# Hybrid SSD, gated linear attention, cross-attention and feed-forward transformer block

A Trainium2 kernel in Tile, and a series of changes to it. Each change is traced through the code, then its result is given.

The kernel runs one transformer block on 1024 tokens: norms, the `w_in` projection, an SSD branch, a gated linear attention branch, cross-attention and a feed-forward part. Most large products go through `Unit` or a like scheme, which forms each 2 × 2 block product from seven products whose fp32 operands are split into float32r high and low parts and summed in PSUM banks, mostly of the tag `acc`. Finished quadrants are queued in `posts`, and `settle` later runs the post that activates, stores or combines them. Python generators, advanced by `run`, interleave side work such as `ssd_prep`, `gla_prep` and `conv` with the steps of a `group`. Intermediates travel through DRAM tiles such as `sz_d`, SBUF slots are shared by key (14 in `op`, 4 in `aux`), and Tile orders all engines from the recorded reads, writes and slot releases.

## The inputs

The reference program's inputs, by name, type and shape:

~~~text
x: float32 [1, 1024, 1024]
mem: float32 [1, 256, 1024]
norm_mix: float32 [1, 1024]
w_in: float32 [1, 1024, 7712]
ssd_conv_w: float32 [1, 4, 1, 1536]
ssd_conv_b: float32 [1, 1536]
ssd_dt_bias: float32 [1, 16]
ssd_A_log: float32 [1, 16]
ssd_D: float32 [1, 16]
ssd_norm: float32 [1, 1024]
gla_w_a2: float32 [1, 16, 512]
gla_b_a: float32 [1, 512]
gla_norm: float32 [1, 256]
w_up_ssd: float32 [1, 1024, 1024]
w_up_gla: float32 [1, 1024, 1024]
w_o: float32 [1, 1024, 1024]
norm_xattn: float32 [1, 1024]
norm_mem: float32 [1, 1024]
w_xq: float32 [1, 1024, 1024]
w_xkv: float32 [1, 1024, 2048]
w_xo: float32 [1, 1024, 1024]
norm_ffn: float32 [1, 1024]
w_ffn_in: float32 [1, 1024, 5632]
w_ffn_out: float32 [1, 2816, 1024]
norm_final: float32 [1024]
~~~

## The kernel

This version passes the check below. Parts that the changes do not touch are left out, as marked.

~~~python
import math
from contextlib import ExitStack
import concourse.bass as bass
import concourse.tile as tile
from concourse import mybir
from concourse._compat import with_exitstack
from concourse.masks import make_identity
F32 = mybir.dt.float32
F32R = mybir.dt.float32r
I32 = mybir.dt.int32
AF = mybir.ActivationFunctionType
ALU = mybir.AluOpType
AX = mybir.AxisListType
P = 128
TOK = 1024
D = 1024
NB = D // P
HALF = TOK // 2
MEM = 256
EPS = 1e-6
Z0, XBC0, DT0, Q0, K0, V0, R0, A0, GS0, GG0 = 0, 1024, 2560, 2576, 3088, 3600, 4624, 5648, 5664, 6688
D_FF = 2816
KP = D_FF // 256
CH = 128
NCH = TOK // CH
NH = 16
GH = 8
TAU = 16.0
XSC = 256 ** -0.5
QSC = 128 ** -0.5
PRIO = 1000
AHEAD = 200
CHAIN = ("B11", "B21", "T1", "B22", "T2", "T3", "T4")
SPACED = ("B11", "T2", "T1", "B21", "T3", "B22", "T4")
class Tensor:
    def __init__(s, e, now):
        s.e, s.now = e, now
    def matmul(s, o, x, y, **kw):
        s.now[0] += math.prod(y.shape[1:]) / 2400 * (1 if y.dtype == F32R else 4)
        return s.e.matmul(o, x, y, **kw)
    def transpose(s, o, x, i):
        s.now[0] += x.shape[0] / 600
        return s.e.transpose(o, x, i)
class Meter:
    def __init__(s, e, now, fixed, each):
        s.e, s.now, s.fixed, s.each, s.t = e, now, fixed, each, 0.0
    def after(s, ap):
        return max(s.t, s.now[0]) + s.fixed + s.each * math.prod(ap.shape[1:])
    def __getattr__(s, name):
        f = getattr(s.e, name)
        def call(*a, **kw):
            s.t = s.after(kw["out"] if "out" in kw else a[0])
            return f(*a, **kw)
        return call
@with_exitstack
def block_kernel(ctx: ExitStack, tc: tile.TileContext, t: dict, out: bass.AP):
    nc = tc.nc
    now = [0.0]
    PE, ACT, SP = Tensor(nc.tensor, now), nc.scalar, nc.sync
    DVE, POOL = Meter(nc.vector, now, 0.06, 1.04e-3), Meter(nc.gpsimd, now, 0.08, 2.25e-3)
    def either(ap, slack=0.0):
        return POOL if POOL.after(ap) - slack < DVE.after(ap) else DVE
    def pool(name, bufs=1, space=None, stack=None):
        kw = {"reuse_waits": "tile"} if space is None else {"space": space}
        return (stack or ctx).enter_context(tc.tile_pool(name=name, bufs=bufs, **kw))
# ... lines 66 to 69 left out
    def dram(name, *shape):
        return dr.tile(list(shape), F32, name=name, tag=name)
# ... lines 72 to 90 left out
    def acc():
        return ps.tile([P, 512], F32, name="acc", tag="acc", bufs=4)
    def bank(dt=F32):
        return ps.tile([P, 512], dt, name="bank", tag="bank", bufs=4)
    add = lambda e, o, a, b: e.tensor_tensor(o, a, b, ALU.add)
    sub = lambda e, o, a, b: e.tensor_tensor(o, a, b, ALU.subtract)
    mul = lambda e, o, a, b: e.tensor_tensor(o, a, b, ALU.mult)
    ahead = lambda: tc.high_priority(offset=AHEAD)
    ALL = slice(0, HALF)
    half = lambda j: slice(j * HALF, (j + 1) * HALF)
    opst, auxst = ExitStack(), ExitStack()
    slots = {}
    def open_slots(key, n, stack):
        slots[key] = (pool(f"sl{len(slots)}{key}", n, stack=stack), n)
    def slot(key, shape=(P, 2, TOK), dt=F32, name="sl"):
        pl, n = slots[key]
        return pl.tile(list(shape), dt, name=name, tag="sl", bufs=n)
    open_slots("op", 14, opst)
    open_slots("aux", 4, auxst)
    sums = {"aux": pool("sa0", 2, stack=auxst)}
    st_early = ExitStack()
    ep = pool("early", 1, stack=st_early)
    st1 = ExitStack()
    vp = pool("vp", 1, stack=st1)
    rbc = vp.tile([P, TOK], F32, name="rbc")
    st0 = ExitStack()
    stg = pool("stg", 3, stack=st0)
    mt = slot("op", name="mt")
    for a in range(2):
        SP.dma_start(mt[:, a], t["mem"][a * P:(a + 1) * P, :])
    ident = cp.tile([P, P], F32, name="ident")
    make_identity(nc, ident)
    triu = cp.tile([P, P], F32, name="triu")
    ones = cp.tile([P, P], F32, name="ones")
    POOL.memset(ones, 1.0)
    POOL.affine_select(out=triu, in_=ones, pattern=[[1, P]], compare_op=ALU.is_ge, fill=0.0, base=0,
                       channel_multiplier=-1)
    mhalf = cp.tile([P, 8], F32, name="mhalf")
    POOL.memset(mhalf, -0.5)
    gcol, at = {}, 0
    cols = cp.tile([P, 2, 112], F32, name="cols")
    def load_rows(which, aps):
        rows = stg.tile([P, P], F32, name="rows", tag="rows", bufs=2)
        at = 0
        for name, ap in aps:
            n = math.prod(ap.shape) // P
            SP.dma_start(rows[at:at + n, :], ap.rearrange("(k p) -> k p", p=P))
            gcol[name] = which, at
            at += n
        def turn():
            p = bank()
            PE.transpose(p[:, :at], rows[:at, :], ident[:at, :at])
            DVE.tensor_copy(cols[:, which, :at], p[:, :at])
        return turn
    turn_first = load_rows(0, (("norm_mem", t["norm_mem"]), ("norm_mix", t["norm_mix"])))
    def col(name, i=0):
        which, at = gcol[name]
        return cols[:, which, at + i:at + i + 1]
    dcol = cp.tile([P, NB], F32, name="dcol")
    dtb = cp.tile([P, NH], F32, name="dtb")
    alog = cp.tile([P, NH], F32, name="alog")
    dd = cp.tile([P, NH], F32, name="dd")
    def late_constants():
        SP.dma_start(dd, t["ssd_D"].partition_broadcast(P))
        SP.dma_start(dtb, t["ssd_dt_bias"].partition_broadcast(P))
        SP.dma_start(alog, t["ssd_A_log"].partition_broadcast(P))
    def rsqrt(o, v, scale):
        DVE.tensor_scalar(o, v, scale, EPS, ALU.mult, ALU.add)
        POOL.tensor_tensor(o, o, mhalf[:, :o.shape[1]], ALU.pow)
    diag = [cp.tile([P, P], F32, name=f"diag{i}") for i in range(2)]
    def spread(p, r, n):
        for c in range(n):
            d = diag[c % 2]
            DVE.tensor_scalar(d, ident, r[:, c:c + 1], None, ALU.mult)
            PE.matmul(p[:, c * P:(c + 1) * P], ones, d, start=True, stop=True)
    def split(src, hi, lo, e=None):
        ACT.activation(hi, src, AF.Copy)
        sub(e or DVE, lo, src, hi)
    def wring():
        return [wp.tile([P, 640], F32R, name=n, tag=n, bufs=3)[:, :528] for n in ("whi", "wlo")]
    class Operands:
        PLAN = {"B11": (((0, 0),), (0, 0), None),
                "B21": (((1, 0),), (1, 0), None),
                "T1": (((0, 1),), (0, 0), (sub, (0, 1), (0, 0))),
                "B22": (((1, 1),), (1, 1), None),
                "T2": ((), (0, 0), (sub, (1, 1), (0, 0))),
                "T3": ((), (0, 1), (sub, (1, 1), (0, 1))),
                "T4": ((), (1, 0), (sub, (1, 0), (0, 0)))}
        def __init__(s, hb, kh, first=None, key="op", swap=0, last_key=None, order=None):
            s.B, s.kh, s.key, s.done, s.swap = {}, kh, key, 0, swap
            s.order = order or tuple(s.PLAN)
            s.last_key = last_key or key
            s.steps = s.build(hb, kh, first or (lambda *a: None))
        def upto(s, n):
            while s.done < min(n, 7 * s.kh):
                next(s.steps)
                s.done += 1
        def __getitem__(s, name):
            s.upto((s.order.index(name) + 1) * s.kh)
            return s.B[name]
        def build(s, hb, kh, first):
            blk = hb if callable(hb) else lambda: hb
            for name in s.order:
# ... lines 194 to 203 left out
    class Unit:
        BANK = {"B11": "x", "B21": "x", "T1": "w", "B22": "w", "T2": "y", "T3": "y", "T4": "y"}
        def __init__(s, W, row0, c0, kh=4, post=None, key="aux", okey=None, side=None):
            s.W, s.row0, s.c0, s.kh, s.post, s.key, s.okey, s.side = W, row0, c0, kh, post, key, okey or key, side or key
            s.raw = s.S1 = s.S2 = None
        def load(s):
            if s.raw is None:
                s.raw = slot(s.key, (P, 2 * s.kh, 256), name="raw")
                SP.dma_start(s.raw, s.W[s.row0:s.row0 + 256 * s.kh, s.c0:s.c0 + 256].rearrange("(k p) c -> p k c", p=P))
        def a(s, i, j):
            return s.raw[:, j * s.kh:(j + 1) * s.kh, i * P:(i + 1) * P]
        def left(s, name):
            A11, A12, A21, A22 = s.a(0, 0), s.a(0, 1), s.a(1, 0), s.a(1, 1)
            e = either(A11, 2.0)
            if name in ("T1", "T2") and s.S1 is None:
                s.S1 = sums[s.side].tile([P, s.kh, P], F32, name="sa", tag="sa", bufs=2)
                add(e, s.S1, A21, A22)
            if name in ("T2", "B22") and s.S2 is None:
                s.S2 = sums[s.side].tile([P, s.kh, P], F32, name="sa", tag="sa", bufs=2)
# ... lines 223 to 228 left out
        def out(s):
            s.o = slot(s.okey, name="o")
        def q(s, i, j):
            return s.o[:, i, half(j)]
        def fin(s, i, j):
            if s.post:
                posts[(s, i, j)] = None
        def step(s, name, B, cs=ALL, again=False):
            s.load()
            kh = s.kh
            if name == "B11":
                s.banks, s.swap, s.u = {}, B.swap, False
                s.out()
            if again:
                wh, wl = s.w
            else:
                with ahead():
                    src = s.left(name)
                    hi, lo = wring()
                    s.w = wh, wl = [x[:, :kh * P].rearrange("p (k c) -> p k c", c=P) for x in (hi, lo)]
                    split(src, wh, wl)
            xh, xl = B[name]
            key = s.BANK[name]
            fresh = key not in s.banks
            if fresh:
                s.banks[key] = acc()
            p = s.banks[key]
            m = 0
            for k in range(kh):
                for x, y in ((wh, xh), (wh, xl), (wl, xh)):
                    PE.matmul(p[:, cs], x[:, k, :], y[:, k, cs], start=fresh and m == 0, stop=m == 3 * kh - 1,
                              skip_group_check=True)
                    m += 1
            s.evac(name, p, cs)
# ... lines 263 to 285 left out
    class PartUnit(Unit):
        def __init__(s, base, *a, **kw):
            super().__init__(*a, **kw)
            s.base = base
        def evac(s, name, p, cs):
# ... lines 291 to 293 left out
            if name == "B21":
                get(0, 0)
                with ahead():
                    add(DVE, q(0, 0), p, b(0, 0))
                return s.done(name)
# ... lines 299 to 304 left out
    def settle(*key):
        k = key if key else next(iter(posts), None)
        if k in posts:
            del posts[k]
            u, i, j = k
            u.post(i, j, u.q(i, j))
    def settle_all():
        while posts:
            settle()
    def settled(us):
        return lambda k, j, ap: settle(us[k // 2], k % 2, j)
    def group(units, B, then=(), nxt=None, frm=6, products=7):
        for u in units:
            u.load()
        then = list(then)
        many = len(units)
        for n, name in enumerate((CHAIN if many > 1 else SPACED)[:products]):
            for x, u in enumerate(units):
                u.step(name, B)
                if many > 1:
                    B.upto((n + 1) * B.kh - (-(x + 1) * B.kh // many))
                if n == 6 and nxt:
                    nxt.upto((x + 1) * nxt.kh // many)
                if n >= frm and then:
                    then.pop(0).load()
                while len(posts) > lag[0]:
                    settle()
                    if n < 4:
                        break
                yield
        for u in then:
            u.load()
    def run(main, *rest, prio=0):
        owed = [0.0] * len(rest)
        for _ in main:
            for i, (g, rate) in enumerate(rest):
                owed[i] += rate
                while owed[i] >= 1.0:
                    owed[i] -= 1.0
                    with tc.high_priority(offset=prio):
                        next(g, None)
    def chain(gs):
        for g in gs:
            yield from g
    def drain(g):
        for _ in g:
            pass
    def singles(units, B, then=()):
        for u, nxt in zip(units, list(units[1:]) + [None]):
            yield from group([u], B, [nxt] if nxt else then)
    def store_rows(dst, func=None):
        def mk(base):
            def post(i, j, ap):
                if func is not None:
                    ACT.activation(ap, ap, func)
                SP.dma_start(dst[base + i * P:base + (i + 1) * P, half(j)], ap)
            return post
        return mk
    def w_in_units(c0, n, mk):
        return [Unit(t["w_in"], 0, c0 + 256 * u, post=mk(256 * u)) for u in range(n)]
    class Stats:
        def __init__(s, pl, tag="sq", bufs=1):
            s.pl, s.tag, s.bufs = pl, tag, bufs
            s.sum = pl.tile([P, TOK], F32, name="ssum", tag="ssum", bufs=1)
            s.r = cp.tile([P, NCH], F32, name="rstd", tag="rstd", bufs=2)
            s.n = [0, 0]
        def take(s, j, ap, cs=ALL):
            dst = s.sum[:, half(j)][:, cs]
            if s.n[j] == 0:
                ACT.activation(dst, ap, AF.Square)
            else:
                q = s.pl.tile([P, HALF], F32, name="sq", tag=s.tag, bufs=s.bufs)[:, cs]
                ACT.activation(q, ap, AF.Square)
                add(either(q), dst, dst, q)
            s.n[j] += 1
        def close(s, j, cs=range(4)):
            p = bank()
            for c in cs:
                PE.matmul(p[:, c:c + 1], s.sum[:, (4 * j + c) * P:(4 * j + c + 1) * P], ones[:, :1], start=True, stop=True)
            rsqrt(s.r[:, 4 * j + cs[0]:4 * j + cs[-1] + 1], p[:, cs[0]:cs[-1] + 1], 1.0 / D)
        def rows(s, j):
            p = bank()
            spread(p, s.r[:, 4 * j:4 * j + 4], 4)
            ACT.activation(s.sum[:, half(j)], p, AF.Copy)
    xt = [slot("op", name="xt") for _ in range(4)]
    kv_raw, kv_bank = {}, [acc]
    def load_kv_w(c0):
        kv_raw[c0] = slot("op", (P, NB, 256), name="raw")
        SP.dma_start(kv_raw[c0], t["w_xkv"][:, c0:c0 + 256].rearrange("(k p) c -> p k c", p=P))
    def load_x(a):
        SP.dma_start(xt[a], t["x"][a * 256:(a + 1) * 256, :].rearrange("(a p) d -> p a d", p=P))
# ... lines 396 to 403 left out
    turn_rest = load_rows(1, (("norm_xattn", t["norm_xattn"]), ("norm_ffn", t["norm_ffn"]),
                              ("ssd_norm", t["ssd_norm"]), ("conv_b", t["ssd_conv_b"]), ("conv_w", t["ssd_conv_w"]),
                              ("b_a", t["gla_b_a"]), ("gla_norm", t["gla_norm"])))
    hs = [slot("aux", name="hs") for _ in range(4)]
    blocks = lambda ss: [b[:, i] for b in ss for i in range(2)]
    hb = blocks(hs)
    xr = cp.tile([P, NCH], F32, name="xr")
    mss = cp.tile([P, 2], F32, name="mss")
# ... lines 412 to 425 left out
    mbc = ep.tile([P, MEM], F32, name="mbc")
    def kv_unit(c0):
# ... lines 428 to 450 left out
        s = stg.tile([P, 2, 256], F32, name="kvs", tag="st")
# ... lines 452 to 460 left out
    def x_steps():
        p = bank()
        spread(p, mss, 2)
        DVE.tensor_copy(mbc, p[:, :MEM])
        yield
        for j in range(2):
# ... lines 467 to 470 left out
            p = bank()
            spread(p, xr[:, 4 * j:4 * j + 4], 4)
            ACT.activation(rbc[:, half(j)], p, AF.Copy)
            yield
            for k in range(NB):
                if k % 4 == 0:
                    xs = slot("op", (P, 4, HALF), name="xs")
                p = bank()
                for a in range(4):
                    c = 4 * j + a
                    PE.transpose(p[:, a * P:(a + 1) * P], xt[c // 2][:, c % 2, k * P:(k + 1) * P], ident)
                DVE.scalar_tensor_tensor(hb[k][:, half(j)], p, col("norm_mix", k), rbc[:, half(j)], ALU.mult, ALU.mult)
                ACT.activation(xs[:, k % 4], p, AF.Copy)
                if k % 4 == 3:
                    SP.dma_start(xT_d[(k - 3) * P:(k + 1) * P, half(j)].rearrange("(k p) s -> p k s", p=P), xs)
                yield
    B = Operands(hb, 4)
    w_in = t["w_in"]
    dt_t = ep.tile([P, NCH, NH], F32, name="dt_t")
    a1_t = ep.tile([P, NCH, NH], F32, name="a1_t")
    HW = 264
    vraw = {}
    def load_v(pr):
        if pr not in vraw:
            rr = vraw[pr] = [vp.tile([P, 4, 2 * HW], F32, name="vraw", tag=f"vraw{h}") for h in range(2)]
# ... lines 496 to 503 left out
    def v_steps():
        for pr in range(2):
# ... lines 506 to 508 left out
            s = {ij: vp.tile([P, 4, HW], F32, name="vq", tag=f"vq{ij[0]}{ij[1]}") for ij in
                 ((0, 0), (0, 1), (1, 0), (1, 1))}
            small = (dt_t, a1_t)[pr]
            def vfin(i, j, ap):
                SP.dma_start(v_d[half(j), 512 * pr + 256 * i:512 * pr + 256 * i + 256]
                             .rearrange("(a p) c -> p a c", p=P), ap[:, :, :256])
                POOL.tensor_copy(small[:, 4 * j:4 * j + 4, 8 * i:8 * i + 8], ap[:, :, 256:])
            sa = vp.tile([P, 4, HW], F32, name="vsa", tag="vsa")
# ... lines 517 to 571 left out
    kv_bank[0] = bank
    run(vg, (kvg, 1.2))
    late_constants()
    st0.close()
    st1.close()
    st2 = ExitStack()
    gp = pool("gprep", 1, stack=st2)
    cs = ep.tile([P, P], F32, name="cs")
    dec = ep.tile([P, P], F32, name="dec")
    ec = ep.tile([P, P], F32, name="ec")
    dtv = ep.tile([P, NCH, NH], F32, name="dtv")
    ebm = ep.tile([P, 4, NCH], F32, name="ebm")
    ebl = ep.tile([P, 4, NCH], F32, name="ebl")
    ewl = ep.tile([P, 4, NCH], F32, name="ewl")
    def conv(u, unit):
        cv = cvp.tile([P, 2, TOK], F32, name="cv", tag="cv", bufs=2)
        for i in range(2):
            b = 2 * u + i
            row, c = unit.o[:, i], cv[:, i]
            tap = lambda m: col("conv_w", m * 12 + b)
            ACT.activation(c, row, AF.Identity, scale=tap(3), bias=col("conv_b", b))
            for m in range(3):
                s_ = 3 - m
                DVE.scalar_tensor_tensor(c[:, s_:], row[:, :TOK - s_], tap(m), c[:, s_:], ALU.mult, ALU.add)
                yield
            ACT.activation(c, c, AF.Silu)
            SP.dma_start(xbc_d[b * P:(b + 1) * P, :], c)
    def ssd_prep():
        bc = lambda r_: r_.unsqueeze(1).to_broadcast([P, NCH, NH])
        xb, e, l, q = (gp.tile([P, NCH, NH], F32, name=n, tag=n) for n in ("xb", "ex", "ln", "po"))
        m = gp.tile([P, NCH, NH], I32, name="pm", tag="pm")
        add(DVE, xb, dt_t, bc(dtb))
        ACT.activation(e, xb, AF.Abs)
        ACT.activation(e, e, AF.Exp, scale=-1.0)
        ACT.activation(l, e, AF.Ln, bias=1.0)
        DVE.tensor_scalar(q, e, -0.25, 1.0 / 3.0, ALU.mult, ALU.add)
        mul(DVE, q, q, e)
        DVE.tensor_scalar(q, q, -1.0, 0.5, ALU.mult, ALU.add)
        mul(DVE, q, q, e)
        DVE.tensor_scalar(q, q, -1.0, 1.0, ALU.mult, ALU.add)
        mul(DVE, q, q, e)
        DVE.tensor_scalar(m, e, 0.02, None, ALU.is_lt)
        DVE.copy_predicated(l, m, q)
        DVE.scalar_tensor_tensor(dtv, xb, 0.0, l, ALU.max, ALU.add)
        ea = gp.tile([P, NH], F32, name="ea", tag="ea")
        ACT.activation(ea, alog, AF.Exp)
        a = gp.tile([P, NCH, NH], F32, name="adt", tag="adt")
        DVE.scalar_tensor_tensor(a, dtv, -1.0, bc(ea), ALU.mult, ALU.mult)
        for i in range(2):
            POOL.tensor_copy(dcol[i * 64:(i + 1) * 64], dd[i * 64:(i + 1) * 64].rearrange("p (j a) -> p a j", a=2)[:, i])
        af = a.rearrange("p c h -> p (c h)")
        yield
        p1, p2, p3 = bank(), bank(), bank()
        PE.matmul(p1[:, :P], triu, af, start=True, stop=True)
        PE.matmul(p2[:, :P], af, triu, start=True, stop=True)
        PE.matmul(p3[:, :P], ones, af, start=True, stop=True)
        ct = gp.tile([P, P], F32, name="ct", tag="ct")
        DVE.tensor_copy(ct, p2[:, :P])
        SP.dma_start(cs_d, ct)
        DVE.tensor_copy(cs, p1[:, :P])
        sub(DVE, dec, p3[:, :P], cs)
        ACT.activation(dec, dec, AF.Exp)
        ACT.activation(ec, p3[:, :P], AF.Exp)
        yield
    def gla_prep():
        w3, wa2 = (gp.tile([48, 512], d, name=n, tag=n) for n, d in (("w3", F32), ("wa2", F32R)))
        for i in range(3):
            SP.dma_start(w3[16 * i:16 * i + 16], t["gla_w_a2"])
        ACT.activation(wa2, w3, AF.Copy)
        sub(DVE, wa2[32:48], w3[32:48], wa2[32:48])
        a3 = gp.tile([P, NCH, 48], F32R, name="a3", tag="a3")
        ACT.activation(a3[:, :, 0:16], a1_t, AF.Copy)
        ACT.activation(a3[:, :, 32:48], a1_t, AF.Copy)
        sub(DVE, a3[:, :, 16:32], a1_t, a3[:, :, 0:16])
        idr = gp.tile([P, P], F32R, name="idr", tag="idr")
        ACT.activation(idr, ident, AF.Copy)
        a1T = gp.tile([48, TOK], F32R, name="a1T", tag="a1T")
        keep = gp.tile([P, TOK], F32, name="keep", tag="keep")
        POOL.memset(keep, 1.0)
        for c in range(NCH):
            POOL.memset(keep[:, c * CH:c * CH + 1], 0.0)
        for j in range(2):
            p = bank()
            for a in range(4):
                PE.matmul(p[:48, a * P:(a + 1) * P], a3[:, 4 * j + a, :], idr, start=True, stop=True)
            DVE.tensor_copy(a1T[:, j * HALF:(j + 1) * HALF], p[:48, :])
        yield
        x_ = gp.tile([P, 4, TOK], F32, name="gx", tag="gx")
        y_ = gp.tile([P, 4, TOK], F32, name="gy", tag="gy")
        pairs = [slice(h, h + 2) for h in range(0, 4, 2)]
        for h in range(4):
            for j in range(2):
                p = bank()
                PE.matmul(p, wa2[:, h * P:(h + 1) * P], a1T[:, half(j)], start=True, stop=True)
                ACT.activation(x_[:, h, half(j)], p, AF.Identity, bias=col("b_a", h))
            ACT.activation(y_[:, h], x_[:, h], AF.Abs)
            if h % 2:
                yield
        for h in pairs:
            ACT.activation(y_[:, h], y_[:, h], AF.Exp, scale=-1.0)
            yield
        for h in pairs:
            ACT.activation(y_[:, h], y_[:, h], AF.Ln, bias=1.0)
            yield
        for h in range(4):
            x, y = x_[:, h], y_[:, h]
            DVE.scalar_tensor_tensor(x, x, 0.0, y, ALU.min, ALU.subtract)
            DVE.tensor_tensor_scan(y, keep, x, 0.0, ALU.mult, ALU.add)
            yv, xv = (v.rearrange("p (c s) -> p c s", s=CH) for v in (y, x))
            bm, bl = yv[:, :, CH // 2 - 1:CH // 2], yv[:, :, CH - 1:CH]
            sub(DVE, xv, yv, bm.to_broadcast([P, NCH, CH]))
            SP.dma_start(bd_d[h * P:(h + 1) * P, :], x)
            POOL.tensor_copy(ebm[:, h], bm.rearrange("p c o -> p (c o)"))
            POOL.tensor_copy(ebl[:, h], bl.rearrange("p c o -> p (c o)"))
            POOL.tensor_copy(ewl[:, h], xv[:, :, CH - 1:CH].rearrange("p c o -> p (c o)"))
            yield
        for e in (ebm, ebl, ewl):
            ACT.activation(e, e, AF.Exp, scale=1.0 / TAU)
        yield
    xu = [Unit(w_in, 0, XBC0 + 256 * u) for u in range(6)]
    zu = w_in_units(Z0, 4, store_rows(sz_d, AF.Silu))
    ru = w_in_units(R0, 4, store_rows(sr_d))
    qk = w_in_units(Q0, 2, store_rows(q_d)) + w_in_units(K0, 2, store_rows(k_d))
    gs = w_in_units(GS0, 4, store_rows(gs_d))
    gg = w_in_units(GG0, 4, store_rows(gg_d))
    prep = chain([ssd_prep(), gla_prep()])
    run(singles(zu, B, xu[:1]), (prep, .3))
    drain(prep)
    st2.close()
    st2 = ExitStack()
    cvp = pool("conv", 1, stack=st2)
    pend = iter(())
    for u in range(6):
        run(group([xu[u]], B, (xu + ru)[u + 1:u + 2]), (pend, 1.0))
        drain(pend)
        pend = conv(u, xu[u])
    drain(pend)
    st2.close()
    st3 = ExitStack()
    sp_ = pool("ssd", 1, stack=st3)
    state = [sp_.tile([P, GH, 64], F32, name=f"state{g}", tag=f"state{g}") for g in range(2)]
# ... lines 713 to 715 left out
    class SSD:
        def __init__(s, c, g):
            s.c, s.g, s.tk, s.i0 = c, g, slice(c * CH, (c + 1) * CH), c * NH + g * GH
        def heads(s, v, n):
            return v[:, s.i0:s.i0 + GH].unsqueeze(2).to_broadcast([P, GH, n])
        def load(s):
            g, tk = s.g, s.tk
            s.L = sp_.tile([P, 8, CH], F32, name="xz", tag="xz", bufs=3)
            SP.dma_start(s.L[:, 0:4], xbc_d[g * 512:(g + 1) * 512, tk].rearrange("(k p) s -> p k s", p=P))
            s.BC = sp_.tile([P, 2, CH], F32, name="bc", tag="bc", bufs=2)
            for i in range(2):
                r0 = 1024 + i * 256 + g * P
                SP.dma_start(s.BC[:, i], xbc_d[r0:r0 + P, tk])
            s.csb = sp_.tile([P, GH, CH], F32, name="csb", tag="csb", bufs=2)
            SP.dma_start(s.csb.rearrange("p h s -> p (h s)"),
                         cs_d[s.i0:s.i0 + GH, :].rearrange("h s -> (h s)").partition_broadcast(P))
            SP.dma_start(s.L[:, 4:8], sz_d[g * 512:(g + 1) * 512, tk].rearrange("(k p) s -> p k s", p=P))
        def lay(s):
# ... lines 734 to 736 left out
            s.cbm = sp_.tile([P, CH], F32, name="cbm", tag="cbm", bufs=2)
            mul(DVE, s.cbm, p[:, :P], triu)
            s.bt = sp_.tile([P, P], F32, name="bt", tag="bt", bufs=2)
# ... lines 740 to 743 left out
            s.xd = sp_.tile([P, GH, 64], F32, name="xd", tag="xd", bufs=2)
            mul(DVE, s.xd, p.rearrange("p (h d) -> p h d", d=64), s.heads(dt_h, 64))
        def decay(s):
            s.e = sp_.tile([P, GH, CH], F32, name="e", tag="e", bufs=2)
# ... lines 748 to 751 left out
            s.xc = sp_.tile([P, GH, 64], F32, name="xc", tag="xc", bufs=1)
# ... lines 753 to 770 left out
        def gate(s):
            s.y = sp_.tile([P, 4, CH], F32, name="y", tag="y", bufs=3)
# ... lines 773 to 776 left out
            sq = sp_.tile([P, 4, CH], F32, name="sq", tag="sq", bufs=1)
            ACT.activation(sq, s.y, AF.Square)
            s.rd = sp_.tile([P, CH], F32, name="rd", tag="rd", bufs=2)
            add(DVE, sq[:, 0:2], sq[:, 0:2], sq[:, 2:4])
            add(DVE, s.rd, sq[:, 0], sq[:, 1])
        def stat(s):
            p = bank()
            PE.matmul(p[:, :1], s.rd, ones[:, :1], start=True, stop=True)
            s.rs = sp_.tile([P, 1], F32, name="rs", tag="rs", bufs=2)
            rsqrt(s.rs, p[:, :1], 1.0 / 512)
        def norm(s):
            p = bank()
            spread(p, s.rs, 1)
            mul(DVE, s.y, s.y, p[:, :P].unsqueeze(1).to_broadcast([P, 4, CH]))
            SP.dma_start(ys_d[s.g * 512:(s.g + 1) * 512, s.tk].rearrange("(k p) s -> p k s", p=P), s.y)
# ... lines 792 to 827 left out
    S = gl.tile([P, 4, 256], F32, name="S", tag="S")
    POOL.memset(S, 0.0)
    attm = [gl.tile([P, 4, CH], F32, name=f"attm{i}", tag=f"attm{i}") for i in range(2)]
# ... lines 831 to 833 left out
    class GLA:
        def __init__(s, c):
            s.c, s.tk = c, slice(c * CH, (c + 1) * CH)
        def load_qk(s):
            s.qk = gl.tile([P, 8, CH], F32, name="qk", tag="qk", bufs=3)
            for i, d in enumerate((q_d, k_d)):
                SP.dma_start(s.qk[:, 4 * i:4 * i + 4], d[:, s.tk].rearrange("(k p) s -> p k s", p=P))
        def load(s):
            tk = s.tk
            s.bd = gl.tile([P, 4, CH], F32, name="bd", tag="bd", bufs=2)
            SP.dma_start(s.bd, bd_d[:, tk].rearrange("(k p) s -> p k s", p=P))
            s.v = gl.tile([P, D], F32, name="v", tag="v", bufs=2)
            SP.dma_start(s.v, v_d[tk, :])
        def decay(s):
            e = gl.tile([P, 4, CH], F32, name="e", tag="e", bufs=1)
            ACT.activation(e, s.bd, AF.Exp, scale=1.0 / TAU)
            DVE.scalar_tensor_tensor(s.qk[:, 0:4], s.qk[:, 0:4], QSC, e, ALU.mult, ALU.mult)
            ACT.activation(s.bd, s.bd, AF.Exp, scale=-1.0 / TAU)
            mul(DVE, s.qk[:, 4:8], s.qk[:, 4:8], s.bd)
        def attend(s):
# ... lines 854 to 857 left out
            s.kt = gl.tile([P, 512], F32, name="kt", tag="kt", bufs=1)
# ... lines 859 to 861 left out
        def start(s):
            s.sm = gl.tile([P, 4, 256], F32, name="sm", tag="sm", bufs=1)
            for h in range(4):
                DVE.tensor_scalar(s.sm[:, h], S[:, h], ebm[:, h, s.c:s.c + 1], None, ALU.mult)
# ... lines 866 to 876 left out
        def out(s):
# ... lines 878 to 882 left out
            s.o = gl.tile([P, 4, 256], F32, name="o", tag="o", bufs=1)
            ss = gl.tile([P, 4], F32, name="ss", tag="ss", bufs=2)
# ... lines 885 to 939 left out
    def load_blocks(src, row0, n, key="m"):
        r = []
        for k in range(n // 2):
            b = slot(key, name="in")
            SP.dma_start(b, src[row0 + 2 * k * P:row0 + (2 * k + 2) * P, :].rearrange("(i p) s -> p i s", p=P))
            r.append(b)
        return r
    def quad(src, base, i, j):
        q = rp.tile([P, HALF], F32, name="ga", tag="ga")
        SP.dma_start(q, src[base + i * P:base + (i + 1) * P, half(j)])
        return q
    HOME = ("aux", "aux", "m", "m")
    JS = (0, 1)
    class Left:
        def __init__(s, mats):
            s.seq, s.raw, s.w, s.ring = [(W, u) for W in mats for u in range(4)], [], [], []
        def load(s, n):
            while len(s.raw) < min(n, len(s.seq)):
                W, u = s.seq[len(s.raw)]
                r = slot("aux", (P, NB, 256), name="raw")
                SP.dma_start(r, W[:, 256 * u:256 * u + 256].rearrange("(k p) c -> p k c", p=P))
                s.raw.append(r)
# ... lines 962 to 973 left out
        def __getitem__(s, n):
            s.upto(n + 2)
            return s.w[n]
    left = Left((t["w_up_ssd"], t["w_up_gla"], t["w_o"], t["w_xq"], t["w_xo"]))
    def paired(keys):
        return [(lambda k=k: slot(k, (P, 2, TOK), F32R, name="hl")) for k in keys]
    def hl(slots_, k):
        if callable(slots_[k]):
            slots_[k] = slots_[k]()
        return slots_[k]
    def into(slots_, k, j, src, e=None):
        x = hl(slots_, k)
        split(src, x[:, 0, half(j)], x[:, 1, half(j)], e)
    def dense(no, ins, post, pre=lambda o, j: None, js=JS):
        todo = [(o, j) for o in range(NB) for j in (js if o + 1 < NB else js[::-1])]
        got = [pre(*x) for x in todo[:2]]
# ... lines 990 to 1003 left out
    EVEN, ODD = ("op",) * 8, ("op",) * 6 + ("aux",) * 2
# ... lines 1005 to 1039 left out
    def presum():
        r = slot("m", (P, 2, D), name="pre")
        for k in range(KP):
# ... lines 1043 to 1045 left out
            s1_ = sums["m"].tile([P, HALF], F32, name="sa", tag="sa", bufs=2)
# ... lines 1047 to 1059 left out
    def quad_of(src):
        return lambda o, j: quad(src, o * P, 0, j)
# ... lines 1062 to 1077 left out
    def gated(g, p):
        ACT.activation(g, g, AF.Tanh, scale=0.5)
        DVE.scalar_tensor_tensor(g, g, 1.0, p, ALU.add, ALU.mult)
    def post_ys(o, j, p, g):
        gated(g, p)
        SP.dma_start(ysg_d[o * P:(o + 1) * P, half(j)], g)
    def post_yg(o, j, p, gy):
        g, y = gy
        gated(g, p)
        add(either(g), g, g, y)
        into(i_wo, o, j, g)
    def residual(store, stats, gain, put, scale=1.0):
        def post(o, j, p, q):
            DVE.scalar_tensor_tensor(q, p, scale, q, ALU.mult, ALU.add)
            SP.dma_start(store[o * P:(o + 1) * P, half(j)], q)
            put(o, j, q, col(gain, o))
            stats.take(j, q)
        return post
    def put_xq(o, j, q, g):
        x = hl(i_xq, o)
        h, l = x[:, 0, half(j)], x[:, 1, half(j)]
        ACT.activation(h, q, AF.Copy, scale=g)
        DVE.scalar_tensor_tensor(l, q, g, h, ALU.mult, ALU.subtract)
    def waiting(g, n):
        for _ in range(n):
            yield
        for _ in g:
            yield
    early = presum()
    run(dense(0, i_ys, post_ys, lambda o, j: gate(gs_d, o, j)), (fetch_gated(yg_d, sr_d, i_yg), 1.0), (waiting(early, 12), 1.0))
    run(dense(1, i_yg, post_yg, lambda o, j: (gate(gg_d, o, j), quad(ysg_d, o * P, 0, j))), (early, 1.1))
    run(dense(2, i_wo, residual(h1_d, s1, "norm_xattn", put_xq, 0.5), quad_of(xT_d)), (early, 1.1))
    kv = []
    def load_kv(h):
        es = [rp.tile([P, 2, 256], F32, name="ga", tag="ga") for _ in range(2)]
# ... lines 1113 to 1118 left out
    xsc = cp.tile([P, NCH], F32, name="xsc")
    def xq_side():
        for _ in range(2):
            yield
        s1.close(0)
        s1.close(1)
        DVE.tensor_scalar(xsc, s1.r, XSC, None, ALU.mult)
        yield
# ... lines 1127 to 1130 left out
    class Att:
        def __init__(s, h, j):
            s.h, s.j = h, j
        def score(s, a2):
# ... lines 1135 to 1149 left out
            mx = cp.tile([P, 2], F32, name="mx", tag="mx", bufs=3)
# ... lines 1151 to 1153 left out
            sm = cp.tile([P, 2], F32, name="sm", tag="sm", bufs=3)
# ... lines 1155 to 1201 left out
    for u in range(D_FF // 256):
        def gpost(i, j, ap):
            mul(either(ap), ap, ap, rbc2[:, half(j)])
            ACT.activation(ap, ap, AF.Silu)
            mul(either(ap), ap, ap, rbc2[:, half(j)])
# ... lines 1207 to 1212 left out
            def put(name, src):
                r0 = (CHAIN.index(name) * KP + u) * P
                SP.dma_start(act_d[r0:r0 + P, :], src)
                did.add((u, name))
# ... lines 1217 to 1230 left out
        up.post = upost
        gu.append([gate, up])
    o_xo = [slot(x, name="o") for x in HOME]
    b_xo = blocks(o_xo)
    def put_xo(o, j, q, g):
        ACT.activation(b_xo[o][:, half(j)], q, AF.Copy, scale=g)
    B = Operands(b_xo, 4, order=("B11", "T1", "B21", "B22", "T2", "T3", "T4"))
    for n, _ in enumerate(dense(4, i_xo, residual(h2_d, u_xo_stats, "norm_ffn", put_xo), quad_of(h1_d), js=(1, 0))):
        if n >= 8:
            B.upto(n - 7)
        if n == 12:
            gu[0][0].load()
        if n == 14:
            gu[0][1].load()
    def ffn_side():
        for _ in range(2):
            yield
        u_xo_stats.close(0)
        yield
        u_xo_stats.rows(0)
        lag[0] = 1
        for _ in range(3):
            yield
        u_xo_stats.close(1)
        yield
        u_xo_stats.rows(1)
        yield
    side = ffn_side()
    lag[0] = 99
    s3 = Stats(rp, "ga", 6)
    gains = [rp.tile([P, HALF], F32, name="ga", tag="ga") for _ in range(2)]
    for i in range(2):
        SP.dma_start(gains[i], t["norm_final"][half(i)].partition_broadcast(P))
    f_o = []
    fq = lambda u, i, j: f_o[u][:, i, half(j)]
    LEFT = {"B11": (0, 0), "B21": (0, 1), "T1": 0, "B22": 3, "T2": 1, "T3": 2, "T4": (1, 1)}
    todo = [(n, k, min(2, KP - k)) for n in range(7) for k in range(0, KP, 2)]
    raws, ops = [], []
    def stream(n_raw, n_ops):
        while len(raws) < min(n_raw, len(todo)):
            n, k, kn = todo[len(raws)]
            r = slot("op", (P, 2, 2, HALF), name="fr")[:, :, :kn]
            src = LEFT[CHAIN[n]]
            if isinstance(src, tuple):
                i, j = src
                w = t["w_ffn_out"][256 * k:256 * (k + kn), half(i)].rearrange("(k j p) c -> j p k c", j=2, p=P)[j]
            else:
                w = down_d[(src * KP + k) * P:(src * KP + k + kn) * P, :].rearrange("(k p) c -> p k c", p=P)
            SP.dma_start(r[:, 0], w)
            SP.dma_start(r[:, 1], act_d[(n * KP + k) * P:(n * KP + k + kn) * P, :].rearrange("(k p) s -> p k s", p=P))
            raws.append(r)
        while len(ops) < min(n_ops, len(todo)):
            n, k, kn = todo[len(ops)]
            keys = ("op", ("aux", "aux", "m", "m", "op", "op")[k // 2]) if n == 6 else ("op", "op")
            x = [slot(key, (P, 2, 2, HALF), F32R, name="fs")[:, :, :kn] for key in keys]
            with ahead():
                for y in range(2):
                    split(raws[len(ops)][:, y], x[y][:, 0], x[y][:, 1])
            ops.append(x)
    yt = {}
    fposts = []
    def fpost(u, i, j, pairs=(0, 1)):
        if j not in yt:
            yt[j] = [slot("op", name="yt") for _ in range(2)]
# ... lines 1295 to 1305 left out
    def finish(j, cs=range(4)):
        s3.close(j, cs)
        for c in cs:
            o = yt[j][c // 2][:, c % 2]
            r = s3.r[:, 4 * j + c:4 * j + c + 1]
            if c % 2:
                ACT.activation(o, o, AF.Copy, scale=r)
            else:
                DVE.tensor_scalar(o, o, r, None, ALU.mult)
            SP.dma_start(out[(4 * j + c) * P:(4 * j + c + 1) * P, :], o)
    def h2(u, i, j):
        return quad(h2_d, i * HALF + u * P, 0, j)
    def fold(u, i, j):
        q = fq(u, i, j)
        h = h2(u, i, j)
        add(either(q), q, q, h)
    def fevac(name, u, p, cs=ALL):
        q = lambda i, j: fq(u, i, j)
        later = lambda i, j, f: fposts.append((f, (u, i, j)))
        with ahead():
            if name == "B11":
                ACT.activation(q(1, 0), p, AF.Copy)
            elif name == "B21":
                add(DVE, q(0, 0), p, h2(u, 0, 0))
                later(0, 0, fpost)
# ... lines 1331 to 1345 left out
    def some(n, name):
        due = [x for x in fposts if x[0] is fold or name not in ("T1", "B22")][:n]
        for x in due:
            fposts.remove(x)
            x[0](*x[1])
    def piece(x, k0, kn, p, u, fresh, cs=ALL):
        w, b = x
        for k in range(kn):
            for m, (a, c) in enumerate(((0, 0), (0, 1), (1, 0))):
                PE.matmul(p[:, cs], w[:, a, k, u * P:(u + 1) * P], b[:, c, k, cs], start=fresh and k0 + k + m == 0,
                          stop=k0 + k == KP - 1 and m == 2, skip_group_check=True)
    run(group(gu[0], B, gu[1]), (side, 1.0))
    for u in range(1, len(gu)):
        gate, up = gu[u]
        last = u + 1 == len(gu)
        drain(group([gate], B, () if last else gu[u + 1][:1]))
        for n, _ in enumerate(group([up], B, () if last else gu[u + 1][1:])):
            if last and n > 1:
                stream(n - 1, n - 3)
    settle_all()
    f_o += [slot(x, name="o") for x in HOME]
    banks, done_1 = None, []
    for x, (n, k, kn) in enumerate(todo):
        name = CHAIN[n]
        stream(x + 3, x + 2)
        if name in ("B11", "T1", "T2") and k == 0:
            banks = [(bank if name == "T1" else acc)() for _ in range(4)]
        fresh = name in ("B11", "T1", "T2")
        cs = slice(0, 256) if n == 6 else ALL
        for u in range(4):
            piece(ops[x], k, kn, banks[u], u, fresh, cs)
        some(1 if n < 5 else 2, name)
        if k + kn == KP:
            for u in range(4):
                fevac(name, u, banks[u], cs)
        if n == 6 and not fposts and 1 in yt and not done_1:
            finish(1)
            done_1.append(1)
    cs = slice(256, 512)
    for u in range(4):
        for x, (n, k, kn) in list(enumerate(todo))[-((KP + 1) // 2):]:
            piece(ops[x], k, kn, banks[u], u, False, cs)
        fevac("T4", u, banks[u], cs)
        if u:
            fpost(u - 1, 1, 0, (1,))
# ... lines 1391 to 1400 left out
_INS = ['x', 'mem', 'norm_mix', 'w_in', 'ssd_conv_w', 'ssd_conv_b', 'ssd_dt_bias', 'ssd_A_log', 'ssd_D', 'ssd_norm',
        'gla_w_a2', 'gla_b_a', 'gla_norm', 'w_up_ssd', 'w_up_gla', 'w_o', 'norm_xattn', 'norm_mem', 'w_xq', 'w_xkv',
        'w_xo', 'norm_ffn', 'w_ffn_in', 'w_ffn_out', 'norm_final']
_FLAT = {'norm_mix', 'ssd_conv_w', 'ssd_conv_b', 'ssd_dt_bias', 'ssd_A_log', 'ssd_D', 'ssd_norm', 'gla_b_a', 'gla_norm',
         'norm_xattn', 'norm_mem', 'norm_ffn', 'norm_final'}
def kernel(**inputs):
# ... lines 1407 to 1411 left out
    for name in _INS:
# ... lines 1413 to 1415 left out
        args[name] = nc.dram_tensor(f"in_{name}_dram", a.shape, mybir.dt.from_np(a.dtype), kind="ExternalInput").ap()
    out = nc.dram_tensor("out_0_dram", (TOK, D), F32, kind="ExternalOutput").ap()
# ... lines 1418 to 1422 left out
~~~

## The check

Each version is built for the chip and then run in the instruction-level simulator with its race detector on. The run must end, and the outputs must be finite and agree with the reference within bounds. A version can fail by a data race (a PSUM bank conflict among them), a semaphore race, a deadlock, NaN or inf, wrong values, a read of memory that it has not written, or a refusal by the build. The simulator fills memory that was never written with NaN and refuses most reads of bytes that still belong to an earlier tile. Tile gives a tile its slot at its first write; tiles of one tag take their slots in the order in which the code first writes them, while other ready work may be reordered; a deadlock over slots is found when the kernel is built.

## Change 1, to the kernel above

~~~diff
--- before.py
+++ after.py
@@ -585,6 +585,9 @@
     ewl = ep.tile([P, 4, NCH], F32, name="ewl")
     def conv(u, unit):
         cv = cvp.tile([P, 2, TOK], F32, name="cv", tag="cv", bufs=2)
+        if u < 4:
+            z = cvp.tile([P, 2, TOK], F32, name="zr", tag="zr", bufs=2)
+            SP.dma_start(z, sz_d[u * 256:(u + 1) * 256, :].rearrange("(i p) s -> p i s", p=P))
         for i in range(2):
             b = 2 * u + i
             row, c = unit.o[:, i], cv[:, i]
@@ -596,10 +599,14 @@
                 yield
             ACT.activation(c, c, AF.Silu)
             SP.dma_start(xbc_d[b * P:(b + 1) * P, :], c)
+            if u < 4:
+                ACT.activation(z[:, i], z[:, i], AF.Silu)
+                SP.dma_start(sz_d[b * P:(b + 1) * P, :], z[:, i])
     def ssd_prep():
         bc = lambda r_: r_.unsqueeze(1).to_broadcast([P, NCH, NH])
         xb, e, l, q = (gp.tile([P, NCH, NH], F32, name=n, tag=n) for n in ("xb", "ex", "ln", "po"))
         m = gp.tile([P, NCH, NH], I32, name="pm", tag="pm")
+        ACT.preload_act_table_set("natural_log_exp_and_others")
         add(DVE, xb, dt_t, bc(dtb))
         ACT.activation(e, xb, AF.Abs)
         ACT.activation(e, e, AF.Exp, scale=-1.0)
@@ -656,27 +663,20 @@
                 PE.matmul(p[:48, a * P:(a + 1) * P], a3[:, 4 * j + a, :], idr, start=True, stop=True)
             DVE.tensor_copy(a1T[:, j * HALF:(j + 1) * HALF], p[:48, :])
         yield
-        x_ = gp.tile([P, 4, TOK], F32, name="gx", tag="gx")
-        y_ = gp.tile([P, 4, TOK], F32, name="gy", tag="gy")
-        pairs = [slice(h, h + 2) for h in range(0, 4, 2)]
         for h in range(4):
+            x, y = (gp.tile([P, TOK], F32, name=n, tag=n, bufs=2) for n in ("gx", "gy"))
             for j in range(2):
                 p = bank()
                 PE.matmul(p, wa2[:, h * P:(h + 1) * P], a1T[:, half(j)], start=True, stop=True)
-                ACT.activation(x_[:, h, half(j)], p, AF.Identity, bias=col("b_a", h))
-            ACT.activation(y_[:, h], x_[:, h], AF.Abs)
-            if h % 2:
-                yield
-        for h in pairs:
-            ACT.activation(y_[:, h], y_[:, h], AF.Exp, scale=-1.0)
-            yield
-        for h in pairs:
-            ACT.activation(y_[:, h], y_[:, h], AF.Ln, bias=1.0)
-            yield
-        for h in range(4):
-            x, y = x_[:, h], y_[:, h]
+                ACT.activation(x[:, half(j)], p, AF.Identity, bias=col("b_a", h))
+            ACT.activation(y, x, AF.Abs)
+            yield
+            ACT.activation(y, y, AF.Exp, scale=-1.0)
+            ACT.activation(y, y, AF.Ln, bias=1.0)
+            yield
             DVE.scalar_tensor_tensor(x, x, 0.0, y, ALU.min, ALU.subtract)
             DVE.tensor_tensor_scan(y, keep, x, 0.0, ALU.mult, ALU.add)
+            yield
             yv, xv = (v.rearrange("p (c s) -> p c s", s=CH) for v in (y, x))
             bm, bl = yv[:, :, CH // 2 - 1:CH // 2], yv[:, :, CH - 1:CH]
             sub(DVE, xv, yv, bm.to_broadcast([P, NCH, CH]))
@@ -689,14 +689,15 @@
             ACT.activation(e, e, AF.Exp, scale=1.0 / TAU)
         yield
     xu = [Unit(w_in, 0, XBC0 + 256 * u) for u in range(6)]
-    zu = w_in_units(Z0, 4, store_rows(sz_d, AF.Silu))
+    zu = w_in_units(Z0, 4, store_rows(sz_d))
     ru = w_in_units(R0, 4, store_rows(sr_d))
     qk = w_in_units(Q0, 2, store_rows(q_d)) + w_in_units(K0, 2, store_rows(k_d))
     gs = w_in_units(GS0, 4, store_rows(gs_d))
     gg = w_in_units(GG0, 4, store_rows(gg_d))
     prep = chain([ssd_prep(), gla_prep()])
-    run(singles(zu, B, xu[:1]), (prep, .3))
+    run(singles(zu, B, xu[:1]), (prep, .75))
     drain(prep)
+    settle_all()
     st2.close()
     st2 = ExitStack()
     cvp = pool("conv", 1, stack=st2)
~~~

The change stores `zu` without `Silu`, applies it in `conv` by a round trip through `sz_d`, gives `gx` and `gy` one tile per head in two rotating buffers each, and adds a table preload and `settle_all()`. Two things are to be checked: whether every raw `sz_d` row is stored before `conv` loads it, and whether each `gx` and `gy` buffer has lost its last reader before a later head writes it.

`settle_all()` loops `while posts` and stands after `run(singles(zu, B, xu[:1]), (prep, .75))` has traced all four `zu` units. All 16 quadrants of 128 × 512 therefore have their store traced by then. `conv` is a generator: the load in `conv(0)` is traced at the first `next` inside the group of `xu[1]`. DRAM buffers are tiles from `dr.tile`, so each load waits for the stores to its rows. For u from 0 to 3 the loads cover rows 0–1023 once, `AF.Silu` is applied once, and `b = 2 * u + i` returns each block to its own rows.

`gx` and `gy` have two slots each, so head h + 2 takes the slots of head h. The last readers of head h are the store to `bd_d` and the `POOL` copies into `ebm`, `ebl` and `ewl`. They are traced before the `AF.Identity` of head h + 2 and wait for nothing of it, so the release always comes. The preloaded set holds both exp and ln, by the Trainium skill's page "ScalarE: Activation LUTs", and the preload names no tile. `cv` and `zr` together take 32 KiB in a partition, no more than `gx` and `gy` took in `gprep` of the kernel at the top, and `gprep` is closed before `conv` opens.

Verdict: it passes the check.

Result: the version passed the check.

## Change 2, on top of change 1

~~~diff
--- before.py
+++ after.py
@@ -606,8 +606,9 @@
         bc = lambda r_: r_.unsqueeze(1).to_broadcast([P, NCH, NH])
         xb, e, l, q = (gp.tile([P, NCH, NH], F32, name=n, tag=n) for n in ("xb", "ex", "ln", "po"))
         m = gp.tile([P, NCH, NH], I32, name="pm", tag="pm")
-        ACT.preload_act_table_set("natural_log_exp_and_others")
         add(DVE, xb, dt_t, bc(dtb))
+        ea = gp.tile([P, NH], F32, name="ea", tag="ea")
+        ACT.activation(ea, alog, AF.Exp)
         ACT.activation(e, xb, AF.Abs)
         ACT.activation(e, e, AF.Exp, scale=-1.0)
         ACT.activation(l, e, AF.Ln, bias=1.0)
@@ -620,8 +621,6 @@
         DVE.tensor_scalar(m, e, 0.02, None, ALU.is_lt)
         DVE.copy_predicated(l, m, q)
         DVE.scalar_tensor_tensor(dtv, xb, 0.0, l, ALU.max, ALU.add)
-        ea = gp.tile([P, NH], F32, name="ea", tag="ea")
-        ACT.activation(ea, alog, AF.Exp)
         a = gp.tile([P, NCH, NH], F32, name="adt", tag="adt")
         DVE.scalar_tensor_tensor(a, dtv, -1.0, bc(ea), ALU.mult, ALU.mult)
         for i in range(2):
@@ -663,8 +662,9 @@
                 PE.matmul(p[:48, a * P:(a + 1) * P], a3[:, 4 * j + a, :], idr, start=True, stop=True)
             DVE.tensor_copy(a1T[:, j * HALF:(j + 1) * HALF], p[:48, :])
         yield
+        xs, ys = ([gp.tile([P, TOK], F32, name=f"{n}{h}", tag=f"{n}{h}") for h in range(4)] for n in ("gx", "gy"))
         for h in range(4):
-            x, y = (gp.tile([P, TOK], F32, name=n, tag=n, bufs=2) for n in ("gx", "gy"))
+            x, y = xs[h], ys[h]
             for j in range(2):
                 p = bank()
                 PE.matmul(p, wa2[:, h * P:(h + 1) * P], a1T[:, half(j)], start=True, stop=True)
@@ -672,7 +672,13 @@
             ACT.activation(y, x, AF.Abs)
             yield
             ACT.activation(y, y, AF.Exp, scale=-1.0)
-            ACT.activation(y, y, AF.Ln, bias=1.0)
+            yield
+        for h in range(4):
+            x, y = xs[h], ys[h]
+            if h == 0:
+                lb = gp.tile([P, 1], F32, name="lb", tag="lb")
+                DVE.tensor_scalar(lb, ys[3][:, TOK - 1:], 0.0, 1.0, ALU.mult, ALU.add)
+            ACT.activation(y, y, AF.Ln, bias=lb)
             yield
             DVE.scalar_tensor_tensor(x, x, 0.0, y, ALU.min, ALU.subtract)
             DVE.tensor_tensor_scan(y, keep, x, 0.0, ALU.mult, ALU.add)
~~~

The change drops the table preload, computes `ea` earlier, gives each head its own `gx` and `gy` tiles, and runs the `Ln` steps after all `Exp` steps with a bias tile `lb`. Two things are to be checked: whether the eight full-width tiles fit in `gprep` beside its other tiles, and whether `lb` holds 1.0 in every partition before any `Ln` reads it.

Each of `gx0` to `gx3` and `gy0` to `gy3` is [128, 1024] fp32, 4 KiB in a partition, so the eight take 32 KiB. The kernel printed at the top keeps two tiles of [P, 4, TOK] in the same `gprep`, 16 KiB each, which is also 32 KiB beside the same `keep`, `a1T` and smaller tiles. Beyond that only `lb`, one column, is added. Every tag has one tile, so no head waits for another head's slot.

The first loop traces `AF.Exp` for all four heads before the second loop starts. `ys[3]` then holds exp(-|x|), a finite number from 0 to 1. `ys[3][:, TOK - 1:]` is one column on 128 partitions, and times 0.0 plus 1.0 it gives 1.0 in each. `lb` is written at h = 0 ahead of the first `AF.Ln` of that loop; every `Ln` there reads it as a tile and waits for that `DVE` write. The `Ln` that overwrites `ys[3]` waits for the read.

`ea` moves up, but `late_constants()` has already traced the load of `alog`, and `a` still reads the same tile.

Verdict: it passes the check.

Result: the version passed the check.

## Change 3, on top of change 1

~~~diff
--- before.py
+++ after.py
@@ -689,7 +689,7 @@
             ACT.activation(e, e, AF.Exp, scale=1.0 / TAU)
         yield
     xu = [Unit(w_in, 0, XBC0 + 256 * u) for u in range(6)]
-    zu = w_in_units(Z0, 4, store_rows(sz_d))
+    zu = w_in_units(Z0, 4, store_rows(sz_d, AF.Silu))
     ru = w_in_units(R0, 4, store_rows(sr_d))
     qk = w_in_units(Q0, 2, store_rows(q_d)) + w_in_units(K0, 2, store_rows(k_d))
     gs = w_in_units(GS0, 4, store_rows(gs_d))
~~~

The change passes `AF.Silu` to `store_rows` for the `zu` units again, while the load, activation and store of `sz_d` in `conv` stay. Two things are to be checked: whether each `sz_d` row that `SSD.load` reads has had `Silu` applied exactly once, and whether the loads in `conv` come after the `zu` stores of the same rows.

`store_rows(sz_d, AF.Silu)` makes `post` run `ACT.activation(ap, ap, func)` in place and then store the quadrant, so `sz_d` receives silu(z). `conv` then loads the same rows for u from 0 to 3, runs `ACT.activation(z[:, i], z[:, i], AF.Silu)` and stores them back. All 1024 rows that `SSD.load` puts into `s.L[:, 4:8]` hold silu(silu(z)). For z = 1 that is 0.49 where 0.73 belongs; for z = -1 it is -0.12 where -0.27 belongs.

The order holds: `settle_all()` empties `posts` before the first `conv` load is traced, and each load waits for the stores of its rows. The order holds and every value is finite and written, so neither a race nor an unwritten read arises.

The error factor is 0.68 for the first example and 0.43 for the second, so it changes with z. The norm in `SSD` multiplies a whole token of the group by one `s.rs`, which cannot cancel a factor that differs from row to row. The distorted gate goes through `ys_d` into the SSD branch and on to `out`, whose values are wrong.

Verdict: it gives wrong values.

Result: the version gave wrong values.

~~~text
output 0 (1, 1024, 1024): relative error 1.747e-01 (under 2e-2 is asked for); farthest at (0, 925, 231): 7.909271240234375 for -16.186748504638672
~~~
